# Branch C softmax tiles staged by DMA into an F32R buffer before their PE transposes, with a new schedule seed

A Trainium2 kernel in raw Bass, reviewed for correctness before it was run.

## The reference

~~~python
import jax
import jax.numpy as jnp
from jax import lax
import numpy as np
D_MODEL = 1024
BATCH = 1
SEQ = 256
DEPTH = 2
N_MEM = 256
BLOCK = 128
ROPE_THETA = 10000.0
EPS = 1e-6
NEG = -1e30
MAX_POS_OFFSET = 1024
A_HEADS = 8
A_KV_HEADS = 2
A_GROUP = A_HEADS // A_KV_HEADS
A_HD = 64
A_WINDOW = 128
B_HEADS = 8
B_Q_LORA = 384
B_KV_LORA = 256
B_NOPE = 64
B_ROPE = 32
B_V = 64
C_PATTERNS = ((128, 1), (512, 4), (2048, 16))
N_C_GROUPS = len(C_PATTERNS)
C_HEADS = 8
C_HD = 64
M_HEADS = 4
M_HD = 128
N_BRANCH = 4
BRANCH_W = 512
D_FF = 4 * D_MODEL
IN_SIZES = ((A_HEADS * A_HD, A_KV_HEADS * A_HD, A_KV_HEADS * A_HD, B_Q_LORA, B_KV_LORA, B_ROPE)
            + (C_HEADS * C_HD,) * (3 * N_C_GROUPS)
            + (M_HEADS * M_HD, N_BRANCH * D_MODEL))
N_IN = sum(IN_SIZES)
IN_SPLITS = tuple(int(s) for s in np.cumsum(IN_SIZES)[:-1])
kernel_name = 'hybrid_gated_swa_mla_dilated_mem_block'
def rms_norm(x, g):
    xf = x.astype(jnp.float32)
    y = xf * lax.rsqrt(jnp.mean(xf * xf, axis=-1, keepdims=True) + EPS)
    return (y * g.astype(jnp.float32)).astype(x.dtype)
def rope_tables(positions, dim):
    inv = ROPE_THETA ** (-jnp.arange(0, dim, 2, dtype=jnp.float32) / dim)
    ang = positions.astype(jnp.float32)[..., None] * inv
    return jnp.cos(ang), jnp.sin(ang)
def apply_rope(x, cos, sin):
    xf = x.astype(jnp.float32)
    x1, x2 = jnp.split(xf, 2, axis=-1)
    c = cos[:, :, None, :]
    s = sin[:, :, None, :]
    return jnp.concatenate([x1 * c - x2 * s, x2 * c + x1 * s], axis=-1).astype(x.dtype)
def banded_attention(q, k, v, max_dist, sinks=None):
    n, length, hk, grp, hd = q.shape
    nb = -(-length // BLOCK)
    pad = nb * BLOCK - length
    if pad:
        q = jnp.pad(q, ((0, 0), (0, pad), (0, 0), (0, 0), (0, 0)))
        k = jnp.pad(k, ((0, 0), (0, pad), (0, 0), (0, 0)))
        v = jnp.pad(v, ((0, 0), (0, pad), (0, 0), (0, 0)))
    qb = q.reshape(n, nb, BLOCK, hk, grp, hd)
    def two_blocks(t):
        tb = t.reshape(n, nb, BLOCK, hk, t.shape[-1])
        prev = jnp.pad(tb, ((0, 0), (1, 0), (0, 0), (0, 0), (0, 0)))[:, :-1]
        return jnp.concatenate([prev, tb], axis=2)
    kk = two_blocks(k)
    vv = two_blocks(v)
    s = jnp.einsum('nbqhgd,nbkhd->nbhgqk', qb, kk).astype(jnp.float32) * (hd ** -0.5)
    qi = jnp.arange(BLOCK)[:, None]
    kj = jnp.arange(2 * BLOCK)[None, :]
    dist = qi - kj + BLOCK
    band = (dist >= 0) & (dist <= max_dist)
    valid_prev = (jnp.arange(nb)[:, None, None] > 0) | (kj >= BLOCK)[None]
    mask = band[None] & valid_prev
    s = jnp.where(mask[None, :, None, None], s, NEG)
    lse = jax.nn.logsumexp(s, axis=-1)
    if sinks is not None:
        lse = jnp.logaddexp(lse, sinks.astype(jnp.float32)[None, None, :, :, None])
    p = jnp.exp(s - lse[..., None]).astype(v.dtype)
    o = jnp.einsum('nbhgqk,nbkhd->nbqhgd', p, vv).reshape(n, nb * BLOCK, hk, grp, hd)[:, :length]
    lse = lse.transpose(0, 1, 4, 2, 3).reshape(n, nb * BLOCK, hk, grp)[:, :length]
    return o, lse
def dilated_group(q, k, v, window, dilation):
    b, s, h, hd = q.shape
    length = s // dilation
    def gather(t):
        return t.reshape(b, length, dilation, h, hd).transpose(0, 2, 1, 3, 4).reshape(b * dilation, length, h, hd)
    o, lse = banded_attention(gather(q)[:, :, :, None, :], gather(k), gather(v), window // dilation)
    o = o[:, :, :, 0].reshape(b, dilation, length, h, hd).transpose(0, 2, 1, 3, 4).reshape(b, s, h, hd)
    lse = lse[..., 0].reshape(b, dilation, length, h).transpose(0, 2, 1, 3).reshape(b, s, h)
    return o, lse
def mla_causal_attention(qn, qp, kn, kp, v):
    b, s, h, _ = qn.shape
    nb = s // BLOCK
    scale = (qn.shape[-1] + qp.shape[-1]) ** -0.5
    kpos = jnp.arange(s)
    def one_block(i):
        start = i * BLOCK
        qnb = lax.dynamic_slice_in_dim(qn, start, BLOCK, axis=1)
        qpb = lax.dynamic_slice_in_dim(qp, start, BLOCK, axis=1)
        sc = (jnp.einsum('bqhd,bkhd->bhqk', qnb, kn)
              + jnp.einsum('bqhr,bkr->bhqk', qpb, kp)).astype(jnp.float32) * scale
        qpos = start + jnp.arange(BLOCK)
        sc = jnp.where(kpos[None, :] <= qpos[:, None], sc, NEG)
        p = jax.nn.softmax(sc, axis=-1).astype(v.dtype)
        return jnp.einsum('bhqk,bkhd->bqhd', p, v)
    o = lax.map(one_block, jnp.arange(nb))
    return o.transpose(1, 0, 2, 3, 4).reshape(b, s, h, v.shape[-1])
def memory_attention(q, k, v):
    s = jnp.einsum('bshd,bmhd->bhsm', q, k).astype(jnp.float32) * (q.shape[-1] ** -0.5)
    p = jax.nn.softmax(s, axis=-1).astype(v.dtype)
    return jnp.einsum('bhsm,bmhd->bshd', p, v)
def setup_inputs(seed: int = 0) -> dict:
    key = jax.random.key(seed)
    ks = jax.random.split(key, 32)
    f32 = jnp.float32
    L = DEPTH
    D = D_MODEL
    def nrm(k, shape, scale):
        return jax.random.normal(k, shape, f32) * scale
    def gain(k, shape):
        return 1.0 + 0.1 * jax.random.normal(k, shape, f32)
    x = nrm(ks[0], (BATCH, SEQ, D), 1.0)
    mem = nrm(ks[1], (BATCH, N_MEM, D), 1.0)
    offsets = jax.random.randint(ks[2], (BATCH, 1), 0, MAX_POS_OFFSET, dtype=jnp.int32)
    positions = (offsets + jnp.arange(SEQ, dtype=jnp.int32)[None, :]).astype(jnp.int32)
    return {
        'x': x,
        'mem': mem,
        'positions': positions,
        'g_mix': gain(ks[3], (L, D)),
        'w_in': nrm(ks[4], (L, D, N_IN), D ** -0.5),
        'b_gate': nrm(ks[5], (L, N_BRANCH * D), 0.1),
        'a_qn': gain(ks[6], (L, A_HD)),
        'a_kn': gain(ks[7], (L, A_HD)),
        'a_sink': nrm(ks[8], (L, A_HEADS), 0.5),
        'b_qa_norm': gain(ks[9], (L, B_Q_LORA)),
        'b_kva_norm': gain(ks[10], (L, B_KV_LORA)),
        'b_w_uq': nrm(ks[11], (L, B_Q_LORA, B_HEADS * (B_NOPE + B_ROPE)), B_Q_LORA ** -0.5),
        'b_w_ukv': nrm(ks[12], (L, B_KV_LORA, B_HEADS * (B_NOPE + B_V)), B_KV_LORA ** -0.5),
        'b_qn': gain(ks[13], (L, B_NOPE + B_ROPE)),
        'b_kn': gain(ks[14], (L, B_NOPE + B_ROPE)),
        'c_qn': gain(ks[15], (L, N_C_GROUPS, C_HD)),
        'c_kn': gain(ks[16], (L, N_C_GROUPS, C_HD)),
        'm_g_mem': gain(ks[17], (L, D)),
        'm_w_kv': nrm(ks[18], (L, D, 2 * M_HEADS * M_HD), D ** -0.5),
        'm_qn': gain(ks[19], (L, M_HD)),
        'm_kn': gain(ks[20], (L, M_HD)),
        'w_branch': nrm(ks[21], (L, N_BRANCH, BRANCH_W, D), BRANCH_W ** -0.5),
        'w_out': nrm(ks[22], (L, D, D), D ** -0.5),
        'g_mlp': gain(ks[23], (L, D)),
        'w_up': nrm(ks[24], (L, D, D_FF), D ** -0.5),
        'w_down': nrm(ks[25], (L, D_FF, D), D_FF ** -0.5),
    }
def reference(x, mem, positions, g_mix, w_in, b_gate, a_qn, a_kn, a_sink, b_qa_norm, b_kva_norm,
              b_w_uq, b_w_ukv, b_qn, b_kn, c_qn, c_kn, m_g_mem, m_w_kv, m_qn, m_kn,
              w_branch, w_out, g_mlp, w_up, w_down):
    B, S, D = x.shape
    cos_h, sin_h = rope_tables(positions, A_HD)
    cos_r, sin_r = rope_tables(positions, B_ROPE)
    for l in range(DEPTH):
        h = rms_norm(x, g_mix[l])
        parts = jnp.split(h @ w_in[l], IN_SPLITS, axis=-1)
        a_q, a_k, a_v, b_cq, b_ckv, b_kr = parts[:6]
        c_parts = parts[6:6 + 3 * N_C_GROUPS]
        m_q, gate_pre = parts[6 + 3 * N_C_GROUPS:]
        qa = apply_rope(rms_norm(a_q.reshape(B, S, A_HEADS, A_HD), a_qn[l]), cos_h, sin_h)
        ka = apply_rope(rms_norm(a_k.reshape(B, S, A_KV_HEADS, A_HD), a_kn[l]), cos_h, sin_h)
        va = a_v.reshape(B, S, A_KV_HEADS, A_HD)
        o_a, _ = banded_attention(qa.reshape(B, S, A_KV_HEADS, A_GROUP, A_HD), ka, va,
                                  A_WINDOW - 1, a_sink[l].reshape(A_KV_HEADS, A_GROUP))
        o_a = o_a.reshape(B, S, BRANCH_W)
        q_up = (rms_norm(b_cq, b_qa_norm[l]) @ b_w_uq[l]).reshape(B, S, B_HEADS, B_NOPE + B_ROPE)
        kv_up = (rms_norm(b_ckv, b_kva_norm[l]) @ b_w_ukv[l]).reshape(B, S, B_HEADS, B_NOPE + B_V)
        qn = rms_norm(q_up[..., :B_NOPE], b_qn[l, :B_NOPE])
        qp = apply_rope(rms_norm(q_up[..., B_NOPE:], b_qn[l, B_NOPE:]), cos_r, sin_r)
        kn = rms_norm(kv_up[..., :B_NOPE], b_kn[l, :B_NOPE])
        vb = kv_up[..., B_NOPE:]
        kp = apply_rope(rms_norm(b_kr, b_kn[l, B_NOPE:])[:, :, None, :], cos_r, sin_r)[:, :, 0, :]
        o_b = mla_causal_attention(qn, qp, kn, kp, vb).reshape(B, S, BRANCH_W)
        outs = []
        lses = []
        for g, (win, dil) in enumerate(C_PATTERNS):
            cq, ck, cv = c_parts[3 * g:3 * g + 3]
            qc = apply_rope(rms_norm(cq.reshape(B, S, C_HEADS, C_HD), c_qn[l, g]), cos_h, sin_h)
            kc = apply_rope(rms_norm(ck.reshape(B, S, C_HEADS, C_HD), c_kn[l, g]), cos_h, sin_h)
            vc = cv.reshape(B, S, C_HEADS, C_HD)
            o_g, lse_g = dilated_group(qc, kc, vc, win, dil)
            outs.append(o_g)
            lses.append(lse_g)
        wts = jax.nn.softmax(jnp.stack(lses, axis=0), axis=0).astype(x.dtype)
        o_c = jnp.einsum('gbsh,gbshd->bshd', wts, jnp.stack(outs, axis=0)).reshape(B, S, BRANCH_W)
        mkv = rms_norm(mem, m_g_mem[l]) @ m_w_kv[l]
        mk = rms_norm(mkv[..., :M_HEADS * M_HD].reshape(B, N_MEM, M_HEADS, M_HD), m_kn[l])
        mv = mkv[..., M_HEADS * M_HD:].reshape(B, N_MEM, M_HEADS, M_HD)
        mq = rms_norm(m_q.reshape(B, S, M_HEADS, M_HD), m_qn[l])
        o_m = memory_attention(mq, mk, mv).reshape(B, S, BRANCH_W)
        o = jnp.stack([o_a, o_b, o_c, o_m], axis=2)
        y = jnp.einsum('bsnc,ncd->bsnd', o, w_branch[l])
        gates = jax.nn.sigmoid((gate_pre + b_gate[l]).astype(jnp.float32)).astype(x.dtype)
        gates = gates.reshape(B, S, N_BRANCH, D)
        x = x + jnp.einsum('bsnd,de->bse', gates * y, w_out[l])
        u = rms_norm(x, g_mlp[l]) @ w_up[l]
        x = x + jnp.square(jax.nn.relu(u)) @ w_down[l]
    return x
_drawn_inputs = setup_inputs
def setup_inputs(seed=0):
    import zlib
    import numpy as np
    out = dict(_drawn_inputs(seed))
    spreads = {}
    factors = {'b_gate': 4.575,
     'a_qn': 4.505,
     'a_kn': 4.406,
     'a_sink': 45.464,
     'b_qa_norm': 4.429,
     'b_qn': 4.456,
     'b_kn': 4.724,
     'c_qn': 4.92,
     'c_kn': 4.946,
     'm_g_mem': 5.206,
     'm_qn': 7.822,
     'm_kn': 8.0}
    for name, (base, spread) in spreads.items():
        noise = np.random.default_rng([zlib.crc32(name.encode()), seed]).standard_normal(out[name].shape)
        drawn = base * np.exp(spread * noise) if base else spread * noise
        out[name] = jnp.asarray(drawn.astype(out[name].dtype))
    for name, factor in factors.items():
        out[name] = (out[name] * factor).astype(out[name].dtype)
    return out
~~~

## The kernel before

This version passed the check below.

Parts that the change does not touch are left out, as marked.

~~~python
from contextlib import ExitStack
import numpy as np
import concourse.bass as bass
from concourse import mybir
P = 128
F32 = mybir.dt.float32
F32R = mybir.dt.float32r
BF16 = mybir.dt.bfloat16
I32 = mybir.dt.int32
ALU = mybir.AluOpType
ACT = mybir.ActivationFunctionType
AX_X = mybir.AxisListType.X
D, S, DEPTH = 1024, 256, 2
TT = S // P
DC = D // P
HD, HR = 64, 32
A_H, A_KV = 8, 2
B_H, B_Q, B_C, B_R = 8, 384, 256, 32
B_W = HD + B_R
C_G, C_H = 3, 8
M_H, M_D = 4, 128
BW, FF = 512, 4 * D
DILATION = (1, 4, 16)
EPS, NEG, THETA = 1e-6, -1e30, 10000.0
COL = {"aq": 0, "akv": 512, "cq": 768, "ckv": 1152, "c": 1440, "mq": 1440 + 9 * 512, "gate": 1440 + 10 * 512}
N_IN = COL["gate"] + 4 * D
assert S == 2 * P and DILATION[0] == 1 and all(d % TT == 0 and d * P >= S for d in DILATION[1:])
C_BLOCKS = TT + C_G - 1
C_FROM = (0, P // 2, 0, P // 2)
assert len(C_FROM) == C_BLOCKS and S == 2 * P
UC, NW = 2, 512
RAW, RING = 4, 4
BANKS = 4
HEADS = "AMBC"
STATS, STAT_W, TOPS = 4, TT * A_H, 16
P_RING, PT_RING = {"C": 4, "": 4, "o": 4}, {"A": 12, "M": 2, "B": 12, "C": 4}
UPS, UW = FF // NW, 2 * P
GCOL = {"g_mix": 0, "g_mlp": DC, "m_g_mem": 2 * DC, "b_qa_norm": 3 * DC, "b_kva_norm": 3 * DC + 3,
        "m_qn": 3 * DC + 5, "m_kn": 3 * DC + 6, "b_qn": 3 * DC + 7, "b_kn": 3 * DC + 8}
G_COLS = 3 * DC + 9
GROW = {"aq": 0, "ak": HD, "bq": 8 * HD, "kr": 8 * HD + B_R}
GROW.update({"cq%d" % g: (2 + g) * HD for g in range(C_G)})
GROW.update({"ck%d" % g: (2 + C_G + g) * HD for g in range(C_G)})
GROW_W = 8 * HD + 2 * B_R
SCALE = {"A": HD ** -0.5, "B": B_W ** -0.5, "C": HD ** -0.5, "M": M_D ** -0.5}
MASK = {("A", 0): (P, P), ("A", 1): (S, S), ("B", 0): (P, P), ("B", 1): (0, S),
        ("C", 0): (2 * S, C_BLOCKS * P), ("C", 1): (3 * S, C_BLOCKS * P)}
SWAPPED = 3 * S
MASK_W = 2 * S + 2 * SWAPPED
LATE = P // 2
assert all(d // TT <= LATE for d in DILATION)
STAT = {"h": ("h", 0), "y": ("r", 0), "lat": ("r", 0), "lat3": ("r", 3), "m": ("r", 0), "r0": ("r", 0), "r1": ("r", 4)}
KR = NW - 4 * B_R
assert B_C + B_R <= KR and HD == 2 * B_R
C_JOBS = (4, 6, 8, 10)
assert len(C_JOBS) == TT * C_H // 4
ROOMS, STAGED = "efmoq", 4.2
LOADS = 7
ALL_LOADS = 9 * DEPTH - 1
FREQ = HD // 2 + B_R // 2
class Item:
    def __init__(self, kind, engine, cost, order, needs, a, since=0.0):
        self.since = since
        self.kind, self.engine, self.cost, self.order, self.needs, self.a = kind, engine, cost, order, needs, a
        self.opens, self.spare, self.closed_by = 0, 0, []
        self.banks, self.uses = [], []
        self.end, self.tail, self.led = None, None, False
    def glue(self, after):
        self.tail, after.led = after, True
        self.needs += [n for n in after.needs if n[0] is not self and n not in self.needs]
ROUNDS, HOP = 7, 0.15
SEED, SHIFTS = 13, 400
LOOK = {"PE": 0.1, "ACT": 0.25, "DVE": 0.25, "POOL": 0.0, "DMA": 0.0}
def arrange(items):
    shortest, kept = None, None
    for _ in range(ROUNDS):
        placed = place(items)
        if placed is None:
            break
        if shortest is None or placed["PE"][-1].end < shortest:
            shortest, kept = placed["PE"][-1].end, [it.order for it in items]
        feeds, wanted = {}, {}
        for it in items:
            for before, lag in it.needs:
                feeds.setdefault(before, []).append((it, lag))
            if it.tail:
                feeds.setdefault(it, []).append((it.tail, None))
        for it in sorted(items, key=lambda i: -i.end):
            by = [(after.end - after.cost if after.engine == "PE" else wanted[after])
                  - (lag if lag is not None else HOP if after.engine != it.engine else 0.0) for after, lag in feeds.get(it, ())]
            wanted[it] = min(by) - it.cost if by else None
# ... lines 92 to 98 left out
def shift(items):
    rng = np.random.default_rng(SEED)
    placed = place(items)
    for _ in range(SHIFTS):
        pe = placed["PE"]
        waits = [(it.end - it.cost, it.end - it.cost - before.end) for before, it in zip(pe, pe[1:]) if it.end - it.cost > max(before.end + 0.02, 20.0)]
        if not waits:
# ... lines 106 to 129 left out
def place(items):
# ... lines 131 to 149 left out
    while left:
# ... lines 151 to 173 left out
        for it in (it, it.tail) if it.tail else (it,):
# ... lines 175 to 184 left out
            for after in followers.get(it, ()):
                missing[after] -= 1
                if not missing[after] and not after.led:
                    slack = late if after.engine == "PE" and after.kind != "chunk" and after.needs[0][0].kind not in ("load_x", "residual") else 0.0
                    at = max(b.end + (lag if lag is not None else 0.0 if b.engine == after.engine else hop + slack)
                             for b, lag in after.needs)
                    at = max(at, after.since)
                    waiting[after.engine].append((at, after))
    return placed
def act_cost(n, pointers=0):
    return 0.19 + n / 1200 + 0.09 * pointers
def dve_cost(n):
    return 0.155 + n / 960
def plan():
    items, last_of = [], {}
    units, jobs, steps = [], [], []
    n = {"chunk": 0, "norm": 0, "tok": 0, "step": 0, "tile": 0, "group": 0, "mix": 0, "gate": 0, "table": 0,
         "v": 0, "ready": 0, "pv": 0, "osplit": 0, "rotated": 0, "move": 0, "up": 0, "msplit": 0, "pselect": 0,
         "ring": 0, "scale": 0, "lent": 0, **{"stage_" + room: 0 for room in ROOMS}, "side": 0}
    axis = [0.0]
    def item(kind, engine, cost, needs, order=None, chain=None, since=0.0, **a):
        it = Item(kind, engine, cost, axis[0] if order is None else order,
                  [b if isinstance(b, tuple) else (b, None) for b in needs if b is not None], a, since)
        chain = kind if chain is None else chain
        if chain:
            if chain in last_of:
                it.needs.append((last_of[chain], None))
            last_of[chain] = it
        items.append(it)
        return it
    def count(what):
        n[what] += 1
        return n[what] - 1
    stat_turn, stat_last, tok_turns, tok_ready_at, tok_ready_of = {}, {}, {}, {}, {}
    plain_turns, plain_last = {}, {}
    unit_chunks = []
    held = {"sq": [], "x": [], "xjobs": (), "early": [], "heads": []}
    class Job:
        pass
    def new_job(w, cn):
        job = Job()
        job.j, job.w, job.cn, job.last, job.taken, job.opener, job.lent, job.masked, job.summed = len(jobs), w, cn, None, None, None, None, None, None
        jobs.append(job)
        return job
    def unit(w, row, kn, col, cn, l, stat, chunk, first, last, job=None, up=None, sides=((0, 1),)):
# ... lines 230 to 236 left out
        lo = item("lo", "DVE", dve_cost(kn * cn), [hi], order=ahead, u=u)
        own = []
        name, c0 = STAT[stat]
        for i0, i1, rest in [(i, i + up.span, r) for i in range(0, kn, up.span) for r in (False, True)] if up is not None else ():
# ... lines 241 to 381 left out
    left_homes, left_rooms, gains_at, x_loads = {}, {}, {}, []
    def stage(tok, room, c0, c1, done, ready, after=None):
        readers = left_rooms.get(room, [])
        left_rooms[room] = []
        st = held["sent"] = item("stage", "ACT", 0.5, [done, after, *readers], order=axis[0], after=after, behind=readers, home=homes[tok], room=room, c0=c0, c1=c1,
                  ready=ready, scaled=scaled_at[tok], k=count("stage_" + room))
        return st
    def turns(tok, count_, width, dest, mode="plain", gain=None, l=0, order=None, room=None, after=None):
        plain_turns[dest] = []
        staged = None
# ... lines 392 to 395 left out
        for c in range(0, count_, 2):
# ... lines 397 to 399 left out
            if staged:
                left_rooms[room].append(tok_turns[tok][-1])
    def head_turns(tok, i, side, gain, l, room=None, after=None):
        plain_turns["%sBn%d" % (side, i)] = []
        done, job = tok_ready_of[tok]
# ... lines 405 to 438 left out
    def head_steps(l, branch, hs, tt, heads):
# ... lines 440 to 483 left out
        if branch == "A" and not tt:
            sc.a["lent"] = count("side")
            held["side"] = sc
        elif branch == "A":
            held["side"].glue(sc)
        sc.opens, sc.spare = 0 if branch == "A" and not tt else held_banks, branch == "M"
        sc.closed_by = [None] * sc.opens
        for d in ds:
            plain_last.setdefault(d, []).append(sc)
        if branch == "C" and unglued[branch]:
            unglued[branch].pop(0).glue(sc)
        fit = {"A": P_RING[""] if tt else len(sts), "C": side}.get(branch, len(sts))
        copies, last_pick = [], [0]
        for n_in, st in enumerate(sts):
            if n_in % fit == 0:
                masks_of, scaled_of = [], []
            before = st["before"]
            mk = item("mask", "DVE", dve_cost(st["blocks"] * P) + 0.15,
                      [sc] + [t for b in before for t in b["turns"]] + (held["heads"] if branch == "C" else []),
                      st=st, of=sc, at=spots[n_in][0], col=spots[n_in][1], e=count("tile"),
                      pv=held["heads"][0] if branch == "C" else None)
            if sc.opens:
                sc.closed_by[spots[n_in][0]] = mk
            if ring == "o":
                mk.needs += [(split_at[b], None) for b in "BM" if b in split_at]
            sc.a["masks"] = mk
            masks_of.append(mk)
            if (n_in + 1) % fit and n_in + 1 < len(sts):
                continue
            these = sts[n_in + 1 - len(masks_of):n_in + 1]
            for st, own in zip(these, masks_of):
                odd = branch == "C" and st["h"] % 2
                ex = item("exp", "ACT", act_cost(st["blocks"] * P, 1) + 0.2, [own], st=st, tile=own)
                scaled_of.append(item("pnorm", "DVE", 0.2 + dve_cost(st["blocks"] * P) + (0.2 if odd or branch == "A" and tt else 0.0), [ex],
                                      st=st, mate=these[0] if odd else None))
            for st, nm in zip(these, scaled_of):
                odd = branch == "C" and st["h"] % 2
                joined = branch == "A" and tt
                blocks = st["blocks"] // 2 if odd or joined else st["blocks"]
                if branch == "C":
                    nm = scaled_of[-1]
                st["turns"] = []
                free_at = st["pt_free"]["pv"] if isinstance(st["pt_free"], dict) else st["pt_free"]
                pt = item("pturn", "PE", 0.06 + 0.108 * blocks, [nm], st=st, m=blocks, step=these[-1]["s"] if branch == "C" else st["s"], odd=odd)
                pt.opens = 1
                pc = item("pcopy", "ACT", 2 * act_cost(blocks * P // 2) if odd else act_cost(st["blocks"] * P), [pt, (free_at, 3.0) if free_at is not None and free_at.kind == "vmove" else free_at],
                          chain="pcopy", of=pt, st=st, m=blocks, free=free_at, odd=odd)
                pt.closed_by = [pc]
                if joined:
                    pc = item("pselect", "POOL", 1.0, [pc], of=pt, st=st, k=count("pselect"))
                    last_pick[0] = pc.a["k"] + 1
                st["turns"].append(pt)
                copies.append(pc)
        ready_steps.extend(sts)
        ready_copies.extend(copies)
        if branch == "B" and not (tt and sts[-1]["ends"]):
            return
        sts, copies = list(ready_steps), list(ready_copies)
        del ready_steps[:], ready_copies[:]
# ... lines 543 to 548 left out
    def values_of(l, branch, tt, sts, copies, vs, picked):
        first, i = sts[0], sts[0]["i"]
        blocks = sum(P - q0 for q0 in C_FROM) / P if branch == "C" else first["blocks"]
        cost = 0.109 * len(sts) * blocks + 0.25 if branch != "M" else 0.218 * blocks
        pv = item("pv", "PE", cost, copies + [(values_at[v], 3.0 if values_at[v].kind == "vmove" else None) for v in vs], sts=sts,
                  first=first["first"], k=count("pv"), values=[values_at[v] for v in vs], group=group_at[i], picked=picked)
        if branch == "A" and tt:
            unglued["A"].pop(0).glue(pv)
# ... lines 557 to 559 left out
        if branch == "C":
            on = item("oevict", "DVE", dve_cost(BW // TT), [pv, split_at.get(branch)], branch=branch, tt=tt, pv=pv, k=count("lent"))
            lent.append(on)
            outs_at[l, branch, tt] = on
# ... lines 564 to 845 left out
def hybrid_block(nc, x, mem, positions, inv_freq, g_mix, w_in, b_gate, a_qn, a_kn, a_sink, b_qa_norm, b_kva_norm,
# ... lines 847 to 855 left out
    for it in placed["PE"]:
        it.a["prior"], it.a["freed"] = [], []
        for b, closes in zip(it.banks, it.closed_by):
# ... lines 859 to 861 left out
            closer[b] = closes
        if it.kind in ("turn", "scores", "pturn", "gains_turn"):
            it.a["full"] = []
            for b in it.banks:
                filled[b] += 1
                it.a["full"].append(filled[b])
    first_chunk = next(it for it in placed["PE"] if it.kind == "chunk")
    gains_turn = next(it for it in placed["PE"] if it.kind == "gains_turn")
    shared = 0
    for it in placed["ACT"]:
# ... lines 872 to 878 left out
    with ExitStack() as ctx:
        def sb(name, shape, dt=F32):
            return ctx.enter_context(nc.sbuf_tensor(name, shape, dt))
        def sem(name):
            return ctx.enter_context(nc.semaphore(name))
        xs = sb("xs", [P, TT, D])
        raw = sb("raw", [P, RAW, UC * NW])
        w_hi = sb("w_hi", [P, RING, UC * NW], F32R)
        w_lo = sb("w_lo", [P, RING, UC * NW], F32R)
        both = {n: sb(n + "_both", [P, DC, 2, S], F32R) for n in "hr"}
        stat = {n: (both[n][:, :, 0], both[n][:, :, 1]) for n in "hr"}
        q_c, k_c = sb("q_c", [P, C_G, C_H // 2, S]), sb("k_c", [P, C_G, C_H // 2, S])
        v_c = sb("v_c", [P, C_G, TT, BW])
        early_at = -(-nc.sbuf_base // 32) * 32
        early = sb("early", [P, 38 * S])
        o_at = -(-nc.sbuf_base // 32) * 32
        o_t = sb("o_t", [P, 3, BW // P, S])
        raw_tok = {room: nc.alloc_sbuf_tensor_at("raw_tok_" + room, [P, TT, NW], F32R, offset=at)
                   for room, at in (("e", early_at + 6 * S * 4), ("f", early_at + 10 * S * 4), ("m", early_at + 30 * S * 4),
                                    ("o", o_at + BW // P * S * 4))}
        raw_tok["o"], raw_tok["q"] = (raw_tok["o"][:, :, side * S:(side + 1) * S] for side in range(2))
        tok = sb("tok", [P, 2, D])
        sq = sb("sq", [P, D])
        rot = sb("rot", [P, D])
        prob, probT = sb("prob", [P, P_RING[""], S + 2]), sb("probT", [P, PT_RING["M"], S])
        g_row = sb("g_row", [P, GROW_W])
        g_all = sb("g_all", [P, DEPTH, G_COLS])
        sink = sb("sink", [P, A_H])
        cos2, sin2 = sb("cos2", [P, TT, HD]), sb("sin2", [P, TT, HD])
        cosr, sinr = sb("cosr", [P, TT, B_R]), sb("sinr", [P, TT, B_R])
        g_cos, g_sin = sb("g_cos", [P, 2, TT, HD]), sb("g_sin", [P, 2, TT, HD])
        mask = sb("mask", [P, MASK_W], BF16)
        no_mask, nothing = sb("no_mask", [P, 1]), sb("nothing", [P, 1])
        ident = sb("ident", [P, P], F32R)
        one = ident[:].bitcast(F32)
        sums, root = sb("sums", [P, STATS, STAT_W]), sb("root", [P, STATS, STAT_W])
        power, inverse = sb("power", [P, STAT_W]), sb("inverse", [P, 1])
        eps_f = {n: sb("eps_" + n, [P, TT]) for n in ("mix", "mlp", "mem")}
        neg_top = sb("neg_top", [P, TOPS])
        neg_sink = sb("neg_sink", [P, A_H])
        factor = {n: sb("factor_" + n, [P, TT]) for n in ("mix", "mlp", "mem")}
        den = sb("den", [P, TOPS])
        at = [0]
        def part(n):
# ... lines 923 to 936 left out
        mem_home = nc.dram_tensor("mem_home", [P, DC, S], F32, kind="Internal").ap()
# ... lines 938 to 969 left out
        ps_d = ctx.enter_context(nc.psum_tensor("ps_d", [P, 2, TT, NW], F32))
        ps_b = ctx.enter_context(nc.psum_tensor("ps_b", [P, BANKS, NW], F32))
        raw_landed = [sem("raw_landed%d" % i) for i in range(RAW)]
        hi_split, lo_split = sem("hi_split"), sem("lo_split")
        unit_done = sem("unit_done")
        set_free = [sem("set_free%d" % i) for i in range(2)]
        bank_full = [sem("bank_full%d" % i) for i in range(BANKS)]
        bank_free = [sem("bank_free%d" % i) for i in range(BANKS)]
        hi_turned = sem("hi_turned")
        squares, squares_summed = sem("squares"), sem("squares_summed")
        means_ready, root_ready = sem("means_ready"), sem("root_ready")
        gain_table = sem("gain_table")
        tok_ready, scaled = sem("tok_ready"), sem("scaled")
        sin_turned, cos_turned = sem("sin_turned"), sem("cos_turned")
        up_taken, up_squared = [sem("up_taken%d" % c) for c in range(UW // P)], sem("up_squared")
        up_rounded, up_split = sem("up_rounded"), sem("up_split")
        masked, prob_ready, pv_done = sem("masked"), sem("prob_ready"), sem("pv_done")
        prob_scaled, v_moved = sem("prob_scaled"), [sem("v_moved%d" % i) for i in range(2)]
        o_hi_split, o_split = sem("o_hi_split"), sem("o_split")
        up_summed = sem("up_summed")
        heads_out, tok_staged = sem("heads_out"), {room: sem("tok_staged_" + room) for room in ROOMS}
        side_scored = [sem("side_scored%d" % i) for i in range(TT)]
        v_ready = sem("v_ready")
        gate_ready, y_added = sem("gate_ready"), sem("y_added")
        bias_landed = [sem("bias_landed%d" % i) for i in range(2)]
        mem_landed = [sem("mem_landed%d" % i) for i in range(TT)]
        mask_swapped, prob_picked = sem("mask_swapped"), sem("prob_picked")
        mem_copied, mem_stored, mem_split = sem("mem_copied"), sem("mem_stored"), sem("mem_split")
        mem_rounded = sem("mem_rounded")
        gains_landed = sem("gains_landed")
        x_landed, freq_landed = [sem("x_landed%d" % i) for i in range(3)], sem("freq_landed")
        seeded = sem("seeded")
        pool_const, dve_const, ident_ready = sem("pool_const"), sem("dve_const"), sem("ident_ready")
# ... lines 1003 to 1034 left out
        prob_o = o_t[:, 1:3].rearrange("p b c s -> p (b c s)")[:, 0:P_RING["o"] * (S + 2)].rearrange("p (i c) -> p i c", c=S + 2)
        def prob_of(st):
            return {"C": prob_c, "o": prob_o}.get(st["ring"], prob)[:, st["slot"], st["off"]:]
        def by_halves(place, g):
# ... lines 1039 to 1049 left out
        def _(sp):
            at_u = {}
            for u, w in enumerate(units):
# ... lines 1053 to 1066 left out
                if l in at_u:
                    if l and u == at_u[l]:
                        sp.wait_ge(gain_table, count["table"] // DEPTH * l)
                    for dst, src in row_gains(l)[2 * (u - at_u[l]):2 * (u - at_u[l]) + 2]:
                        sp.dma_start(dst, src.broadcast_to([P, src.shape[1]]), allow_slow_non_contiguous=True).then_inc(gains_landed, 16)
# ... lines 1072 to 1081 left out
        def _(pool):
            nc.gpsimd.memset(no_mask[:], 0.0).then_inc(seeded, 1)
            nc.gpsimd.memset(one, 0.0).then_inc(pool_chain, 1)
            nc.gpsimd.memset(power[:], -0.5)
            nc.gpsimd.memset(inverse[:], -1.0)
# ... lines 1087 to 1101 left out
            for it in placed["POOL"]:
                a = it.a
                if it.kind == "pow":
# ... lines 1105 to 1107 left out
                    by = inverse[:] if a["factor"] == "mlp" else power[:, 0:w]
                    nc.gpsimd.tensor_tensor(to, sums[:, slot, 0:w], by, ALU.pow).then_inc(root_ready, 1)
                elif it.kind == "table":
                    i, rw, rope = a["i"], a["rw"], a["rope"]
# ... lines 1112 to 1130 left out
                elif it.kind == "selects":
# ... lines 1132 to 1155 left out
                    own, other = mask[:, 2 * S:2 * S + SWAPPED], mask[:, 2 * S + SWAPPED:MASK_W]
                    pool.dma_start(other[0:LATE], own[LATE:P]).then_inc(mask_swapped, 16)
                    pool.dma_start(other[LATE:P], own[0:LATE]).then_inc(mask_swapped, 16)
        @block.scalar
        def _(act):
# ... lines 1161 to 1166 left out
            for it in placed["ACT"]:
# ... lines 1168 to 1186 left out
                elif it.kind == "square":
# ... lines 1188 to 1197 left out
                    else:
# ... lines 1199 to 1206 left out
                        else:
                            act.wait_ge(mem_landed[a["tt"]], 16 * (a["l"] + 1))
                            of = mem_in[:, a["tt"]]
                        nc.scalar.activation(sq[:], of, ACT.Square, accum_out=sums[:, slot, 0:1]).then_inc(squares, 1)
                elif it.kind == "take":
                    job, seg, tile = a["job"], a["segs"][0], home_of(homes[a["tok"]])
# ... lines 1213 to 1233 left out
                elif it.kind == "evict":
# ... lines 1235 to 1259 left out
                    elif a["mode"] == "plain":
# ... lines 1261 to 1268 left out
                        if a["dest"][:2] == "qC":
                            nc.scalar.activation(to[HD:P, :, :, LATE:P], src[HD:P, :, :, 0:LATE], ACT.Copy, scale=scale)
                            nc.scalar.activation(to[HD:P, :, :, 0:LATE], src[HD:P, :, :, LATE:P], ACT.Copy, scale=scale)
                            to, src = to[0:HD], src[0:HD]
                        nc.scalar.activation(to, src, ACT.Copy, scale=scale).then_inc(bank_free[b], 1)
                    else:
                        name, c0 = STAT[a["dest"]]
# ... lines 1276 to 1284 left out
                elif it.kind == "pcopy":
# ... lines 1286 to 1288 left out
                    if a["free"] is not None:
                        left_by(act, a["free"])
                    to, src = turned_prob_of(st)[:, 0:m * P], ps_b[:, b, 0:m * P]
                    if st["branch"] == "A" and st["tt"]:
                        to = turned_prob_of(st)[:, 0:S].rearrange("p (k q) -> p k q", q=P)
                        src = src.unsqueeze(1).broadcast_to([P, TT, P])
                    if a["odd"]:
                        to, src = (w.rearrange("p (k q) -> p k q", q=P) for w in (to, src))
                        nc.scalar.activation(to[:, :, LATE:P], src[:, :, 0:LATE], ACT.Copy)
                        to, src = to[:, :, 0:LATE], src[:, :, LATE:P]
                    nc.scalar.activation(to, src, ACT.Copy).then_inc(bank_free[b], 1)
                elif it.kind == "copyv":
# ... lines 1301 to 1308 left out
                        continue
                    act.wait_ge(root_ready, a["root"].a["q"] + 1)
                    if a["after"] is not None:
                        act.wait_ge(pv_done, a["after"].a["k"] + 1)
                    of = ps_d[:, j % 2, :, P:2 * P] if dest == "vA" else ps_d[:, j % 2]
                    for tt in range(TT):
                        last = nc.scalar.activation(values[dest][:, tt], of[:, tt], ACT.Copy, scale=factor[a["factor"]][:, tt:tt + 1])
                    last.then_inc(v_ready if dest == "vA" else set_free[j % 2], 1)
                elif it.kind == "vmove":
                    job, g = a["job"], int(a["dest"][2])
                    act.wait_ge(set_free[job.j % 2], set_value(job))
                    of = values[a["dest"]]
                    for half in range(2):
                        for tt in range(TT):
                            act.dma_start(v_c[(g - 1) * P // 2:g * P // 2, 1 + half, tt], of[tt::TT, half]).then_inc(v_moved[a["k"] % 2], 16)
                elif it.kind == "stage":
                    if a["after"] is not None:
                        act.wait_ge(pv_done, a["after"].a["k"] + 1)
                    if a["ready"] is not None:
                        act.wait_ge(tok_ready, a["ready"] + 1)
                    else:
                        act.wait_ge(scaled, a["scaled"] + 1)
                    for t in a["behind"]:
                        turned(act, t)
                    cut = slice(a["c0"], a["c1"])
                    act.dma_start(raw_tok[a["room"]][:, :, cut].bitcast(F32), home_of(a["home"])[:, :, cut]).then_inc(tok_staged[a["room"]], 16)
                elif it.kind == "loadmem":
                    if a["pv"] is not None:
                        act.wait_ge(pv_done, a["pv"].a["k"] + 1)
                    if a["l"]:
                        act.wait_ge(mem_stored, 16)
                        half = slice(a["tt"] * DC // TT, (a["tt"] + 1) * DC // TT)
                        act.dma_start(mem_turned[:, half], mem_home[:, half]).then_inc(mem_landed[a["tt"]], 16)
                        continue
                    act.dma_start(mem_in[:, a["tt"]], mem[0, a["tt"] * P:(a["tt"] + 1) * P, :])\
                        .then_inc(mem_landed[a["tt"]], 16)
                elif it.kind == "mem_hi":
# ... lines 1346 to 1349 left out
                    for c in range(a["c"], a["c"] + a["m"]):
                        last = nc.scalar.activation(stat[name][0][:, c0 + c], mem_turned[:, c], ACT.Copy, scale=gain_of(a, c))
                    last.then_inc(mem_rounded, 1)
                elif it.kind == "exp":
                    st = a["st"]
                    act.wait_ge(masked, a["tile"].a["e"] + 1)
                    p = prob_of(st)[:, 0:st["blocks"] * P + (st["branch"] == "A")]
                    nc.scalar.activation(p, p, ACT.Exp, bias=top_of(st), scale=-1.0, accum_out=den_of(st)).then_inc(prob_ready, 1)
                elif it.kind == "osplit_hi":
                    for opener in a["groups"]:
                        emptied(act, opener)
                    if a["lent"] is not None:
                        act.wait_ge(heads_out, a["lent"].a["k"] + 1)
                    if a["readers"]:
                        act.wait_ge(unit_done, a["readers"])
                    nc.scalar.activation(stat[a["name"]][0][:, a["c0"]:a["c0"] + BW // P], outs[a["branch"]],
                                         ACT.Copy).then_inc(o_hi_split, 1)
                elif it.kind == "tanh":
                    i, job = a["i"], a["job"]
                    act.wait_ge(set_free[job.j % 2], set_value(job))
                    nc.scalar.activation(gated[:, i % 2], gated[:, i % 2], ACT.Tanh, scale=0.5).then_inc(gate_ready, 1)
                elif it.kind == "loadbias":
                    i = a["i"]
# ... lines 1373 to 1392 left out
        def _(dve):
# ... lines 1394 to 1409 left out
            for it in placed["DVE"]:
# ... lines 1411 to 1562 left out
                elif it.kind == "mask":
# ... lines 1564 to 1568 left out
                    if t.a.get("left"):
                        dve.wait_ge(side_scored[a["at"]], t.a["lent"] + 1)
                    else:
                        dve.wait_ge(bank_full[b], t.a["full"][a["at"]])
# ... lines 1573 to 1598 left out
                elif it.kind == "pnorm":
# ... lines 1600 to 1606 left out
                    if a["mate"] is not None:
                        both = p.rearrange("p (a b c) -> p a b c", b=2, c=P)
                        late = prob_of(a["mate"]).rearrange("p (a b c) -> p a b c", b=2, c=P)[0:LATE, :, 1]
                        dve.wait_ge(prob_scaled, a["mate"]["s"] + 1)
                        nc.vector.tensor_scalar(late, both[0:LATE, :, 1], den_of(st)[0:LATE], None, ALU.mult)
                        p = both[:, :, 0]
                    nc.vector.tensor_scalar(p, p, den_of(st), None, ALU.mult).then_inc(prob_scaled, 1)
                elif it.kind == "oevict":
                    dve.wait_ge(pv_done, a["pv"].a["k"] + 1)
# ... lines 1616 to 1623 left out
                    to = outs[a["branch"]].rearrange("p c (t q) -> p c t q", t=TT)
                    nc.vector.tensor_copy(to[:, :, a["tt"]], ps_b[:, b].rearrange("p (c q) -> p c q", q=P)).then_inc(bank_free[b], 1)
                elif it.kind == "osplit_lo":
                    dve.wait_ge(o_hi_split, a["k"] + 1)
# ... lines 1628 to 1690 left out
        def _(pe):
# ... lines 1692 to 1696 left out
            for it in placed["PE"]:
# ... lines 1698 to 1705 left out
                if it.kind == "gains_first":
                    pe.wait_ge(g_first_landed, 16)
                    nc.tensor.transpose(ps_d[:, 1, 1, 0:DC], g_first, one[0:DC, 0:DC]).then_inc(g_first_turned, 1)
                elif it.kind == "gains_turn":
                    b, n_rows = it.banks[0], DEPTH * G_COLS
                    pe.wait_ge(g_rows_landed, 16 * ALL_LOADS)
                    nc.tensor.transpose(ps_b[:, b, 0:n_rows], g_rows, one[0:n_rows, 0:n_rows]).then_inc(bank_full[b], 1)
                elif it.kind == "chunk":
                    job, up = a["job"], a["up"]
                    if a["first"] and job is not None and job.j >= 2:
                        pe.wait_ge(set_free[job.j % 2], set_value(job) - 1)
                        if job.lent is not None:
                            pe.wait_ge(heads_out, job.lent.a["k"] + 1)
                        if job.summed is not None:
                            pe.wait_ge(up_summed, UW // P * (job.summed.a["k"] // (FF // UW) + 1))
# ... lines 1721 to 1761 left out
                elif it.kind == "turn":
                    (src, i), b, m, wd = a["source"], it.banks[0], a["m"], a["width"]
                    if src == "tok":
                        if a["staged"]:
                            pe.wait_ge(tok_staged[a["staged"].a["room"]], 16 * (a["staged"].a["k"] + 1))
                        elif a["ready"] is not None:
                            pe.wait_ge(tok_ready, a["ready"] + 1)
# ... lines 1769 to 1798 left out
                elif it.kind == "scores":
                    for t in a["turns"]:
                        emptied(pe, t)
                    branch, tt = a["sts"][0]["branch"], a["sts"][0]["tt"]
                    qs, full = slice(tt * P, (tt + 1) * P), a["sts"][0]["blocks"] * P
                    parts = [(0, slice(0, full))] if branch != "C" else [(0, slice(0, S))] + [(g, qs) for g in range(1, C_G)]
                    at_col, spots, lent = 0, a["spots"], a.get("left")
                    if lent:
                        pe.wait_ge(set_free[lent.j % 2], set_value(lent))
                    last_of = {at: n_in for n_in, (at, _) in enumerate(spots)}
                    for g, ks in parts:
                        wide = ks.stop - ks.start
                        for n_in, st in enumerate(a["sts"]):
                            at, c = spots[n_in]
                            h, b, c = st["h"], None if lent else it.banks[at], c + at_col
                            if branch == "A":
                                v = h // (A_H // A_KV)
# ... lines 1816 to 1820 left out
                                q, k = q_m[:, h, qs], k_m[:, h, ks]
                            else:
                                r0 = h % 2 * HD
                                q, k = q_c[r0:r0 + HD, g, h // 2, qs], k_c[r0:r0 + HD, g, h // 2, ks]
                            to = (ps_d[:, lent.j % 2, at] if lent else ps_b[:, b])[:, c:c + wide]
                            if branch == "C":
                                to = ps_b[:, b, tt * S:(tt + 1) * S]
                            if branch == "C" and g:
                                to, k = by_halves(ps_b[:, b, (1 - tt) * S:(2 - tt) * S], g), k.rearrange("p (t i) -> p t i", t=TT)
                            last = nc.tensor.matmul(to, q, k, start=True, stop=True)
                            if at_col + wide == full and last_of[at] == n_in:
                                last.then_inc(side_scored[at] if lent else bank_full[b], 1)
                        at_col += wide
                elif it.kind == "pturn":
                    st, b = a["st"], it.banks[0]
                    pe.wait_ge(prob_scaled, a["step"] + 1)
                    for k in range(a["m"]):
                        own = 2 * k if a["odd"] else k
                        last = nc.tensor.transpose(ps_b[:, b, k * P:(k + 1) * P], prob_of(st)[:, own * P:(own + 1) * P], one)
                    last.then_inc(bank_full[b], 1)
                elif it.kind == "pv":
                    sts = a["sts"]
                    if sts[0]["branch"] == "C":
                        pe.wait_ge(set_free[a["left"].j % 2], set_value(a["left"]))
                        to = ps_d[:, a["left"].j % 2, 0]
                    else:
                        to = ps_b[:, a["group"]["opener"].banks[0]]
                    branch, tt, blocks = sts[0]["branch"], sts[0]["tt"], sts[0]["blocks"]
                    for st in sts:
                        for t in st["turns"]:
                            emptied(pe, t)
                    if a["picked"]:
                        pe.wait_ge(prob_picked, a["picked"])
                    for v in a["values"]:
# ... lines 1855 to 1865 left out
                    else:
                        vs = [{"A": v_a, "B": v_b, "M": v_m}[branch][:, t2] for t2 in range(blocks)]
                    side = 1 if branch == "M" else 2
                    for n_in, k, v in [(n_in, k, v) for n_in in range(0, len(sts), side) for k, v in enumerate(vs)]:
                        for st in sts[n_in:n_in + side]:
                            h = st["h"]
                            vh, r0, c = h // (A_H // A_KV) if branch == "A" else h, h * d % P, h * d // P * P
# ... lines 1873 to 1881 left out
_INS = ["x", "mem", "positions", "inv_freq", "g_mix", "w_in", "b_gate", "a_qn", "a_kn", "a_sink", "b_qa_norm",
        "b_kva_norm", "b_w_uq", "b_w_ukv", "b_qn", "b_kn", "c_qn", "c_kn", "m_g_mem", "m_w_kv", "m_qn", "m_kn",
        "w_branch", "w_out", "g_mlp", "w_up", "w_down"]
def kernel(**inputs):
# ... lines 1886 to 1891 left out
    for name in _INS:
        a = np.ascontiguousarray(inputs[name])
        arrays[f"in_{name}_dram"] = a
        args.append(nc.dram_tensor(f"in_{name}_dram", a.shape, mybir.dt.from_np(a.dtype), kind="ExternalInput").ap())
    out = nc.dram_tensor("out_0_dram", (1, S, D), F32, kind="ExternalOutput").ap()
# ... lines 1897 to 1900 left out
~~~

## The change

The change makes the transposes of branch C's probability tiles cheaper on TensorE. Once both tiles of a pair are normalised, a DMA issued from ACT copies their raw bits from `prob_c` into `raw_prob`, an F32R buffer laid over `tok[:, 1]` and `sq`. The PE then transposes from there with the F32R identity, at a modelled 0.082 instead of 0.108 per block. The planner gets a `pstage` item with a 5.0 lag, and the schedule seed is chosen anew.

~~~diff
--- before.py
+++ after.py
@@ -54,8 +54,9 @@
 assert B_C + B_R <= KR and HD == 2 * B_R
 C_JOBS = (4, 6, 8, 10)
 assert len(C_JOBS) == TT * C_H // 4
 ROOMS, STAGED = "efmoq", 4.2
+PROB_STAGED = 5.0
 LOADS = 7
 ALL_LOADS = 9 * DEPTH - 1
 FREQ = HD // 2 + B_R // 2
 class Item:
@@ -68,9 +69,9 @@
     def glue(self, after):
         self.tail, after.led = after, True
         self.needs += [n for n in after.needs if n[0] is not self and n not in self.needs]
 ROUNDS, HOP = 7, 0.15
-SEED, SHIFTS = 13, 400
+SEED, SHIFTS = 6, 400
 LOOK = {"PE": 0.1, "ACT": 0.25, "DVE": 0.25, "POOL": 0.0, "DMA": 0.0}
 def arrange(items):
     shortest, kept = None, None
     for _ in range(ROUNDS):
@@ -199,9 +200,9 @@
     items, last_of = [], {}
     units, jobs, steps = [], [], []
     n = {"chunk": 0, "norm": 0, "tok": 0, "step": 0, "tile": 0, "group": 0, "mix": 0, "gate": 0, "table": 0,
          "v": 0, "ready": 0, "pv": 0, "osplit": 0, "rotated": 0, "move": 0, "up": 0, "msplit": 0, "pselect": 0,
-         "ring": 0, "scale": 0, "lent": 0, **{"stage_" + room: 0 for room in ROOMS}, "side": 0}
+         "ring": 0, "scale": 0, "lent": 0, "pstage": 0, **{"stage_" + room: 0 for room in ROOMS}, "side": 0}
     axis = [0.0]
     def item(kind, engine, cost, needs, order=None, chain=None, since=0.0, **a):
         it = Item(kind, engine, cost, axis[0] if order is None else order,
                   [b if isinstance(b, tuple) else (b, None) for b in needs if b is not None], a, since)
@@ -515,17 +516,19 @@
                 odd = branch == "C" and st["h"] % 2
                 ex = item("exp", "ACT", act_cost(st["blocks"] * P, 1) + 0.2, [own], st=st, tile=own)
                 scaled_of.append(item("pnorm", "DVE", 0.2 + dve_cost(st["blocks"] * P) + (0.2 if odd or branch == "A" and tt else 0.0), [ex],
                                       st=st, mate=these[0] if odd else None))
+            staged = None
+            if branch == "C":
+                staged = item("pstage", "ACT", 0.5, [scaled_of[-1]], sts=these, k=count("pstage"), step=these[-1]["s"])
             for st, nm in zip(these, scaled_of):
                 odd = branch == "C" and st["h"] % 2
                 joined = branch == "A" and tt
                 blocks = st["blocks"] // 2 if odd or joined else st["blocks"]
-                if branch == "C":
-                    nm = scaled_of[-1]
                 st["turns"] = []
                 free_at = st["pt_free"]["pv"] if isinstance(st["pt_free"], dict) else st["pt_free"]
-                pt = item("pturn", "PE", 0.06 + 0.108 * blocks, [nm], st=st, m=blocks, step=these[-1]["s"] if branch == "C" else st["s"], odd=odd)
+                pt = item("pturn", "PE", 0.06 + (0.082 if staged else 0.108) * blocks, [(staged, PROB_STAGED) if staged else nm], st=st, m=blocks,
+                          step=st["s"], staged=staged, odd=odd)
                 pt.opens = 1
                 pc = item("pcopy", "ACT", 2 * act_cost(blocks * P // 2) if odd else act_cost(st["blocks"] * P), [pt, (free_at, 3.0) if free_at is not None and free_at.kind == "vmove" else free_at],
                           chain="pcopy", of=pt, st=st, m=blocks, free=free_at, odd=odd)
                 pt.closed_by = [pc]
@@ -892,14 +895,16 @@
         early_at = -(-nc.sbuf_base // 32) * 32
         early = sb("early", [P, 38 * S])
         o_at = -(-nc.sbuf_base // 32) * 32
         o_t = sb("o_t", [P, 3, BW // P, S])
+        tok_at = -(-nc.sbuf_base // 32) * 32
+        tok = sb("tok", [P, 2, D])
+        sq = sb("sq", [P, D])
         raw_tok = {room: nc.alloc_sbuf_tensor_at("raw_tok_" + room, [P, TT, NW], F32R, offset=at)
                    for room, at in (("e", early_at + 6 * S * 4), ("f", early_at + 10 * S * 4), ("m", early_at + 30 * S * 4),
                                     ("o", o_at + BW // P * S * 4))}
+        raw_prob = nc.alloc_sbuf_tensor_at("raw_prob", [P, P_RING["C"], NW], F32R, offset=tok_at + D * 4)
         raw_tok["o"], raw_tok["q"] = (raw_tok["o"][:, :, side * S:(side + 1) * S] for side in range(2))
-        tok = sb("tok", [P, 2, D])
-        sq = sb("sq", [P, D])
         rot = sb("rot", [P, D])
         prob, probT = sb("prob", [P, P_RING[""], S + 2]), sb("probT", [P, PT_RING["M"], S])
         g_row = sb("g_row", [P, GROW_W])
         g_all = sb("g_all", [P, DEPTH, G_COLS])
@@ -983,8 +988,9 @@
         sin_turned, cos_turned = sem("sin_turned"), sem("cos_turned")
         up_taken, up_squared = [sem("up_taken%d" % c) for c in range(UW // P)], sem("up_squared")
         up_rounded, up_split = sem("up_rounded"), sem("up_split")
         masked, prob_ready, pv_done = sem("masked"), sem("prob_ready"), sem("pv_done")
+        prob_staged = sem("prob_staged")
         prob_scaled, v_moved = sem("prob_scaled"), [sem("v_moved%d" % i) for i in range(2)]
         o_hi_split, o_split = sem("o_hi_split"), sem("o_split")
         up_summed = sem("up_summed")
         heads_out, tok_staged = sem("heads_out"), {room: sem("tok_staged_" + room) for room in ROOMS}
@@ -1320,8 +1326,12 @@
                     of = values[a["dest"]]
                     for half in range(2):
                         for tt in range(TT):
                             act.dma_start(v_c[(g - 1) * P // 2:g * P // 2, 1 + half, tt], of[tt::TT, half]).then_inc(v_moved[a["k"] % 2], 16)
+                elif it.kind == "pstage":
+                    act.wait_ge(prob_scaled, a["step"] + 1)
+                    pair = slice(a["sts"][0]["slot"], a["sts"][-1]["slot"] + 1)
+                    act.dma_start(raw_prob[:, pair].bitcast(F32), prob_c[:, pair]).then_inc(prob_staged, 16)
                 elif it.kind == "stage":
                     if a["after"] is not None:
                         act.wait_ge(pv_done, a["after"].a["k"] + 1)
                     if a["ready"] is not None:
@@ -1832,12 +1842,19 @@
                                 last.then_inc(side_scored[at] if lent else bank_full[b], 1)
                         at_col += wide
                 elif it.kind == "pturn":
                     st, b = a["st"], it.banks[0]
-                    pe.wait_ge(prob_scaled, a["step"] + 1)
+                    if a["staged"]:
+                        pe.wait_ge(prob_staged, 16 * (a["staged"].a["k"] + 1))
+                    else:
+                        pe.wait_ge(prob_scaled, a["step"] + 1)
                     for k in range(a["m"]):
                         own = 2 * k if a["odd"] else k
-                        last = nc.tensor.transpose(ps_b[:, b, k * P:(k + 1) * P], prob_of(st)[:, own * P:(own + 1) * P], one)
+                        to = ps_b[:, b, k * P:(k + 1) * P]
+                        if a["staged"]:
+                            last = nc.tensor.transpose(to.bitcast(F32R), raw_prob[:, st["slot"], own * P:(own + 1) * P], ident[:])
+                        else:
+                            last = nc.tensor.transpose(to, prob_of(st)[:, own * P:(own + 1) * P], one)
                     last.then_inc(bank_full[b], 1)
                 elif it.kind == "pv":
                     sts = a["sts"]
                     if sts[0]["branch"] == "C":
~~~

## The check

The check is the build for the chip, then a run in the instruction-level simulator with its race detector on. The run must end, and the outputs must be finite and agree with the reference within bounds. The ways it can end:

A. it passes
B. a data race: two accesses to the same memory (SBUF, PSUM or DRAM) that nothing orders, a PSUM bank conflict among them
C. a semaphore race: a wait that different increments can meet, or an increment or clear that is not ordered with a wait and can change what the wait sees
D. deadlock or hang: instructions wait on each other for ever, whether the build finds the cycle, the simulator stops, or the run times out
E. NaN or inf turns up in an output or on the way
F. wrong values: finite, but they differ from the reference by more than the check allows
G. a read of memory that was never written or still holds another tile's data, or an access out of bounds
H. the build refuses the kernel: no space, an operand or instruction that the hardware rules do not allow, or a check of the builder such as low-precision accumulation
I. the chip stops the program with an error

## The review, before the run

**Completion counts of the staging DMA (least trusted).** There is one semaphore, `prob_staged`. Each `pstage` adds 16, and the pair's transposes wait `prob_staged >= 16 * (k + 1)`. That is sound only if DMA k+1 cannot be in flight while a wait for DMA k is pending and DMA k has not landed.

`len(C_JOBS) == TT * C_H // 4` gives four C steps of four tiles per layer. The `fit` table gives C the value `side`, and `mate=these[0]` only makes sense for pairs. So each step issues two `pstage` items: slots 0 and 1, then slots 2 and 3.

The second `pstage` waits only for `prob_scaled` of its own pair. Behind that lie its pnorm, exp and mask. The mask waits for the scores and for the `before` turns, which with four ring slots belong to the previous step. Nothing visible there waits for the first DMA.

In time they overlap too. A pair costs DVE about 2 × 0.84 for masks and about 2.0 for pnorms. The second pair's masks can run while the first pair is in exp, so the second DMA follows by roughly 2 to 4 units. The planner allows 5.0 for one DMA. An ACT `pcopy` of the first pair would order them, but it cannot run before that lag has passed.

From a count of 0, the first transpose's wait for 16 can therefore be met by increments of either DMA. The Trainium skill's DMA page says completion is not FIFO per issuing engine, and asks for one semaphore per in-flight slot. The older code does this: `v_moved[a["k"] % 2]`, `raw_landed` per slot, `tok_staged` per room with `behind` waits. What could save this version is a checker that treats DMAs of one ACT queue as ordered, or a placement that happens to separate every pair.

**`raw_prob` over `tok[:, 1]` and `sq`.** The size is 4 × 512 × 4 = 8192 bytes from `tok_at + 4096`, exactly the second half of `tok` plus `sq`. No wait names their old users, so order must come through other chains. Scores need every C q/k turn. C masks also wait for `held["heads"]`. Later squares follow residual, y, oevict and pv, hence the transposes. Whether a gate or y home lives in `tok[:, 1]` during C cannot be seen, so some risk of a data race stays.

**Reuse of `raw_prob` and `prob_c` slots.** The next mask of a slot waits for that slot's earlier transposes, which waited for their DMA. The next `pstage` follows that mask through exp and pnorm. Apart from the ambiguous count, both reuses are ordered.

**Even tile with the odd half merged in.** The `late` write precedes the odd pnorm's increment. `step=these[-1]["s"]` makes the DMA wait for both tiles. Safe.

**Shapes and initialisation.** Exp covers all 512 columns of each tile, so the DMA reads written data, odd blocks 1 and 3 included. The pair slice is right while pairs start on even slots. The width of `prob_c` is not shown; 512 fits `blocks * P`.

**Dtypes.** The DMA destination is bitcast to F32, so there is no cast on the HWDGE path. The older `stage` does the same. Input, identity and PSUM view of the transpose are all F32R.

**Deadlock.** `pstage` is a planned item with its pnorm in `needs`, and the transpose depends on it. Each engine's order comes from one topological placement. Safe.

**PSUM.** The code for banks, `bank_full` counts and pcopy is unchanged.

**Numerics.** The F32R transpose is meant to move bits. The values reaching pv should match closely.

Chances: A 0.36, B 0.14, C 0.41, D 0.02, E 0.01, F 0.02, G 0.02, H 0.02, I 0.00.
Forecast: C

## The result

The version failed with a semaphore race.

~~~text
SemaphoreRace: PE (I-8735) waits for semaphore $135 prob_staged >= 16, which can be met by Activation (I-1935) (incremented it to 16) and also by Activation (I-1940) (incremented it to 32): on hardware the wait may pass after either.
~~~

## The repair

A later version passed the same check. Against the failing version:

~~~diff
--- before.py
+++ after.py
@@ -983,19 +983,19 @@
         hi_turned = sem("hi_turned")
         squares, squares_summed = sem("squares"), sem("squares_summed")
         means_ready, root_ready = sem("means_ready"), sem("root_ready")
         gain_table = sem("gain_table")
         tok_ready, scaled = sem("tok_ready"), sem("scaled")
         sin_turned, cos_turned = sem("sin_turned"), sem("cos_turned")
         up_taken, up_squared = [sem("up_taken%d" % c) for c in range(UW // P)], sem("up_squared")
         up_rounded, up_split = sem("up_rounded"), sem("up_split")
         masked, prob_ready, pv_done = sem("masked"), sem("prob_ready"), sem("pv_done")
-        prob_staged = sem("prob_staged")
+        prob_staged = [sem("prob_staged%d" % i) for i in range(2)]
         prob_scaled, v_moved = sem("prob_scaled"), [sem("v_moved%d" % i) for i in range(2)]
         o_hi_split, o_split = sem("o_hi_split"), sem("o_split")
         up_summed = sem("up_summed")
         heads_out, tok_staged = sem("heads_out"), {room: sem("tok_staged_" + room) for room in ROOMS}
         side_scored = [sem("side_scored%d" % i) for i in range(TT)]
         v_ready = sem("v_ready")
         gate_ready, y_added = sem("gate_ready"), sem("y_added")
         bias_landed = [sem("bias_landed%d" % i) for i in range(2)]
         mem_landed = [sem("mem_landed%d" % i) for i in range(TT)]
@@ -1324,19 +1324,19 @@
                     job, g = a["job"], int(a["dest"][2])
                     act.wait_ge(set_free[job.j % 2], set_value(job))
                     of = values[a["dest"]]
                     for half in range(2):
                         for tt in range(TT):
                             act.dma_start(v_c[(g - 1) * P // 2:g * P // 2, 1 + half, tt], of[tt::TT, half]).then_inc(v_moved[a["k"] % 2], 16)
                 elif it.kind == "pstage":
                     act.wait_ge(prob_scaled, a["step"] + 1)
                     pair = slice(a["sts"][0]["slot"], a["sts"][-1]["slot"] + 1)
-                    act.dma_start(raw_prob[:, pair].bitcast(F32), prob_c[:, pair]).then_inc(prob_staged, 16)
+                    act.dma_start(raw_prob[:, pair].bitcast(F32), prob_c[:, pair]).then_inc(prob_staged[a["k"] % 2], 16)
                 elif it.kind == "stage":
                     if a["after"] is not None:
                         act.wait_ge(pv_done, a["after"].a["k"] + 1)
                     if a["ready"] is not None:
                         act.wait_ge(tok_ready, a["ready"] + 1)
                     else:
                         act.wait_ge(scaled, a["scaled"] + 1)
                     for t in a["behind"]:
                         turned(act, t)
@@ -1838,19 +1838,19 @@
                             if branch == "C" and g:
                                 to, k = by_halves(ps_b[:, b, (1 - tt) * S:(2 - tt) * S], g), k.rearrange("p (t i) -> p t i", t=TT)
                             last = nc.tensor.matmul(to, q, k, start=True, stop=True)
                             if at_col + wide == full and last_of[at] == n_in:
                                 last.then_inc(side_scored[at] if lent else bank_full[b], 1)
                         at_col += wide
                 elif it.kind == "pturn":
                     st, b = a["st"], it.banks[0]
                     if a["staged"]:
-                        pe.wait_ge(prob_staged, 16 * (a["staged"].a["k"] + 1))
+                        pe.wait_ge(prob_staged[a["staged"].a["k"] % 2], 16 * (a["staged"].a["k"] // 2 + 1))
                     else:
                         pe.wait_ge(prob_scaled, a["step"] + 1)
                     for k in range(a["m"]):
                         own = 2 * k if a["odd"] else k
                         to = ps_b[:, b, k * P:(k + 1) * P]
                         if a["staged"]:
                             last = nc.tensor.transpose(to.bitcast(F32R), raw_prob[:, st["slot"], own * P:(own + 1) * P], ident[:])
                         else:
                             last = nc.tensor.transpose(to, prob_of(st)[:, own * P:(own + 1) * P], one)
~~~

## Why

All `pstage` DMAs count on one semaphore. The `pstage` branch on ACT ends in `.then_inc(prob_staged, 16)`, and the transposes of pair k wait with `pe.wait_ge(prob_staged, 16 * (a["staged"].a["k"] + 1))`. Here k comes from `count("pstage")`, and the items form a chain, so ACT issues them in order of k.

The message fits the first two pairs. A wait for 16 exists only for k = 0. The DMA that brings the count to 16 is k = 0 (I-1935), and the one that brings it to 32 is k = 1 (I-1940).

The order of events is as follows.

1. DVE scales pair 0. ACT passes its wait on `prob_scaled` and issues DMA 0.
2. PE reaches the first transpose of pair 0 and waits for 16.
3. DVE scales pair 1. ACT's next `pstage` waits only for `prob_scaled` of pair 1, then issues DMA 1.

Step 3 waits for nothing that follows step 2. DMA 1 may therefore add to the count while PE is still waiting for DMA 0, and 16 increments taken from a mixture of the two satisfy the wait. A `pcopy` of pair 0 placed before the second `pstage` would have made ACT wait for pair 0's transposes. The report indicates that no such order held between the wait and I-1940.

The lag `(staged, PROB_STAGED)` does not help. It only shapes the planned placement and emits no wait on ACT.

The repair makes `prob_staged` a list of two semaphores. DMA k increments `prob_staged[a["k"] % 2]`, and PE waits on that same semaphore for `16 * (a["staged"].a["k"] // 2 + 1)`. DMA 0 now counts alone on semaphore 0, and DMA 1 on semaphore 1.

The next increment of semaphore 0 comes from k = 2. If each four-tile step stages two pairs, k = 2 reuses pair 0's slots. Its data comes from masks whose `needs` list the turns of `before`, followed by `exp` and `pnorm`. Pair 0's transposes, and hence their waits, then lie before that increment, provided `before` names the earlier users of those slots.

All three changed places are needed: the declaration, the increment and the wait. This is a cure and not only a silenced check, because, given that order, each wait now has a single DMA that can bring it to its value.

The repair leaves the rest of the change as it was: the seed of 6, `PROB_STAGED`, the cost of 0.082, `raw_prob` over `tok[:, 1]` and `sq`, and the F32R transpose. The repaired version passed with all of these, so none of them failed the check in that version.

The evidence does not settle two things. The lines that make `mask` wait for earlier turns are left out, so the order between DMA k + 2 and the wait for DMA k is seen only in the planner's `needs` and in the pass. Whether later pairs would also have been reported is not known, since the tool shows one wait. Making each `pstage` wait for the previous pair's transposes should also remove the race, at the price of overlap; not run.

## On a chip

The fault could do harm on a chip: a DMA from ACT is split over up to 16 engines that each add 1 when done, so early completions of DMA 1 can fill the count while some engines of DMA 0 are still writing, and the PE would transpose stale partitions of `raw_prob`. This rests on the Trainium skill's page "DMA: Bandwidth & Descriptors", which reports such stale partitions on trn2 when two DMAs in flight shared one semaphore. No chip run of this kernel is shown.

## The review in hindsight

The review named the fault and chose the right letter. The deciding step was to ask what the second staging DMA waits for: "Nothing visible there waits for the first DMA." It then put numbers on the overlap, and its statement that "the first transpose's wait for 16 can therefore be met by increments of either DMA" is what the tool reported. The comparison with `v_moved[a["k"] % 2]` pointed at the form the repair took.

One weakness is the 0.36 left on a pass. Part of it rested on "a checker that treats DMAs of one ACT queue as ordered", although the review had just cited the rule that completion is not FIFO per issuing engine. The other escape, a placement that separates every pair, could not be excluded from the lines printed.

The 0.14 for a data race came from the overlay on `tok[:, 1]` and `sq`. The repaired version kept that overlay and passed.

## What to carry to other kernels

When a change adds a DMA inside a loop with one completion semaphore, find what DMA k+1 waits for before it is issued. If that chain passes neither through the consumer's wait for DMA k nor through another wait for DMA k to land, the count 16 · (k + 1) is ambiguous, even when both DMAs come from one engine. Where a wait takes one DMA's count and not the total, give each DMA that may be in flight its own semaphore or order DMA k+1 after the wait for DMA k, and check that the next user of the same semaphore is ordered after the earlier wait. A lag in a planner's cost model is not a wait.
